# A change to a kernel

A Trainium2 kernel in raw Bass. Each change is traced through the code before it is run; then its result is given, and at the end why.

## The inputs

From the reference program:

~~~python
D_MODEL = 1024
BATCH = 1
SEQ = 1024
DEPTH = 2
GRID_W = 64
CTX_LEN = 256
HEAD_DIM = 64
RET_HEADS = D_MODEL // (2 * HEAD_DIM)
NA_HEADS = D_MODEL // (2 * HEAD_DIM)
RET_W = RET_HEADS * HEAD_DIM
NA_W = NA_HEADS * HEAD_DIM
MIX_W = RET_W + NA_W
AB_IN = 4 * RET_W + 3 * NA_W
RET_CHUNK = 128
RET_DECAY_BASE = 5.0
GN_EPS = 1e-5
NA_KH = 8
NA_KW = 16
SWA_HEADS = D_MODEL // HEAD_DIM
SWA_KV_HEADS = SWA_HEADS // 4
SWA_WINDOW = 128
SWA_BLOCK = 128
SWA_IN = (SWA_HEADS + 2 * SWA_KV_HEADS) * HEAD_DIM
ROPE_BASE = 10000.0
MOE_GROUPS = 4
MOE_EPG = 8
MOE_EXPERTS = MOE_GROUPS * MOE_EPG
MOE_TOPK = 2
MOE_FF = D_MODEL // 2
MOE_BLOCK = 128
NORM_EPS = 1e-6
NEG_INF = -1e30
kernel_name = 'hybrid_retention_natten_swa_hmoe_dit'
_drawn_inputs = setup_inputs
def setup_inputs(seed: int = 0) -> dict:
    key = jax.random.key(seed)
    ks = jax.random.split(key, 22)
    d = D_MODEL
    n_even, n_odd = (DEPTH + 1) // 2, DEPTH // 2
    nrm = lambda k, shape, s: jax.random.normal(k, shape, jnp.float32) * s
    decay = RET_DECAY_BASE + jnp.arange(RET_HEADS, dtype=jnp.float32)
    return {
        'x': nrm(ks[0], (BATCH, SEQ, d), 1.0),
        'c': nrm(ks[1], (BATCH, d), 1.0),
        'ctx': nrm(ks[2], (BATCH, CTX_LEN, d), 1.0),
        'c_ctx': nrm(ks[3], (d,), 1.0),
        'ada_w': nrm(ks[4], (DEPTH, d, 6 * d), 0.5 * d ** -0.5),
        'ada_b': nrm(ks[5], (DEPTH, 6 * d), 0.02),
        'norm_g': 1.0 + nrm(ks[6], (DEPTH, 2, d), 0.02),
        'final_g': 1.0 + nrm(ks[7], (d,), 0.02),
        'ab_w_in': nrm(ks[8], (n_even, d, AB_IN), d ** -0.5),
        'ab_w_out': nrm(ks[9], (n_even, MIX_W, d), MIX_W ** -0.5),
        'ret_decay': decay + nrm(ks[10], (n_even, 2, RET_HEADS), 0.1),
        'ret_gn': 1.0 + nrm(ks[11], (n_even, RET_W), 0.02),
        'na_rpb': nrm(ks[12], (n_even, NA_HEADS, 2 * NA_KH - 1, 2 * NA_KW - 1), 0.1),
        'swa_w_in': nrm(ks[13], (n_odd, d, SWA_IN), d ** -0.5),
        'swa_w_out': nrm(ks[14], (n_odd, SWA_HEADS * HEAD_DIM, d), (SWA_HEADS * HEAD_DIM) ** -0.5),
        'swa_sink': nrm(ks[15], (n_odd, SWA_HEADS), 0.5),
        'router_g_w': nrm(ks[16], (DEPTH, d, MOE_GROUPS), d ** -0.5),
        'router_g_b': nrm(ks[17], (DEPTH, MOE_GROUPS), 0.01),
        'router_e_w': nrm(ks[18], (DEPTH, d, MOE_EXPERTS), d ** -0.5),
        'router_e_b': nrm(ks[19], (DEPTH, MOE_EXPERTS), 0.01),
        'expert_w_gu': nrm(ks[20], (DEPTH, MOE_EXPERTS, d, 2 * MOE_FF), d ** -0.5),
        'expert_w_down': nrm(ks[21], (DEPTH, MOE_EXPERTS, MOE_FF, d), MOE_FF ** -0.5),
    }
def setup_inputs(seed=0):
    import zlib
    import numpy as np
    out = dict(_drawn_inputs(seed))
    spreads = {}
    factors = {'norm_g': 3.157,
     'final_g': 8.203,
     'ret_gn': 8.0,
     'na_rpb': 8.0,
     'swa_sink': 64.0,
     'router_g_b': 8.0,
     'router_e_b': 6.137}
    for name, (base, spread) in spreads.items():
        noise = np.random.default_rng([zlib.crc32(name.encode()), seed]).standard_normal(out[name].shape)
        drawn = base * np.exp(spread * noise) if base else spread * noise
        out[name] = __import__('jax').numpy.asarray(drawn.astype(out[name].dtype))
    for name, factor in factors.items():
        out[name] = (out[name] * factor).astype(out[name].dtype)
    return out
~~~

## The kernel

This version passes the check below. Parts that the changes do not touch are left out, as marked.

~~~python
import itertools
from contextlib import ExitStack
import numpy as np
import concourse.bass as bass
from concourse import mybir
ALU = mybir.AluOpType
ACT = mybir.ActivationFunctionType
AXX = mybir.AxisListType.X
F32 = mybir.dt.float32
I32 = mybir.dt.int32
P = 128
D = 1024
# ... lines 13 to 35 left out
C_ID, C_RF, C_RB, C_DI, C_TRI, C_ONE = 0, 128, 256, 384, 512, 640
# ... lines 37 to 44 left out
C_N = C_KEY + 32
# ... lines 46 to 106 left out
def program(nc, A, out):
    with ExitStack() as ctx:
# ... lines 109 to 116 left out
        cst = sb("cst", [P, C_N])
# ... lines 118 to 120 left out
        PS = ctx.enter_context(nc.psum_tensor("PS", [P, 8, 512], F32))
        def R(a, n):
            return ar[:, a:a + n]
        ident = cst[:, C_ID:C_ID + P]
# ... lines 125 to 253 left out
        class Moe:
# ... lines 255 to 283 left out
            def load(self, sp, i):
                x = self.pieces[i]
                if x["freed"] is not None:
                    f = self.pieces[x["freed"]]
                    sp.wait_ge(*done(f"{self.n}_" + dict(g="ga", u="gu", d="dn")[f["part"]], f["last"] + 1))
# ... lines 289 to 309 left out
        for before, after in (("ss1", "fin_ss"), ("n1_ms1", "fin_ms"), ("n1_rt1", "fin_rt"), ("xn1", "c1_xs")):
            share(("{}",), before, after, NT)
        for before, after in (("masks_in", "band_in1"), ("gain_in", "sink_in"), ("cos_in0", "cos_in1"), ("cos_in1", "fg_in")):
            share(("{}",), before, after, 16)
        for before, after in (("dec_ln", "dec_pos"), ("dec_pos", "dec_exp"), ("silu_c", "rpb_scaled")):
# ... lines 315 to 392 left out
        def ada_sp(sp):
# ... lines 394 to 396 left out
            sp.dma_start(cst[:, :], A["cst"]).then_inc(S("consts"), 16)
# ... lines 398 to 472 left out
        def ada_turn(pe, s):
# ... lines 474 to 478 left out
            for c in range(4):
                at = slice(32 * c, 32 * c + 2)
                for k in range(KC):
                    tr = nc.tensor.matmul(PS[32 * c:32 * c + 32, 4 + s, 2 * k:2 * k + 2],
                                          modrow[s][at].rearrange("s (p k) -> s k p", k=KC)[:, k, :], cst[at, C_ID + 32 * c:C_ID + 32 * c + 2],
# ... lines 484 to 509 left out
        def ada_dve(dve):
# ... lines 511 to 522 left out
            nc.vector.tensor_tensor(dec[:, 6], LGM, cst[:, C_PQ:C_PQ + 16], ALU.mult)
            nc.vector.tensor_tensor(dec[:, 7], LGM, cst[:, C_PK:C_PK + 16], ALU.mult)
            nc.vector.tensor_scalar(dec[:, 8], LGM, float(P), None, ALU.mult)
            for h in range(8):
                last = nc.vector.tensor_scalar(DM[:, h * P:h * P + P], cst[:, C_RF:C_RF + P], LGM[:, 2 * h:2 * h + 1], None, ALU.mult)
            ch(last)
            for h in range(8):
                d = DM[:, h * P:h * P + P]
                last = nc.vector.scalar_tensor_tensor(out=d, in0=cst[:, C_RB:C_RB + P], scalar=LGM[:, 2 * h + 1:2 * h + 2],
# ... lines 532 to 535 left out
            ch(nc.vector.tensor_tensor(DV, DV, bcast_mid(cst[:, C_DI:C_DI + P], 8), ALU.mult))
# ... lines 537 to 560 left out
                nc.scalar.activation(ssq[:, t:t + 1], ssq[:, t:t + 1], ACT.Sqrt).then_inc(S(f"n1_rt{l}"), 1)
            def evict(t):
                act.wait_ge(*done(f"n1_tr{l}", t + 1))
                s = 0 if t < XT else 1
                for k in range(KC // 2):
                    last = nc.scalar.activation(hT[l][:, k, t * P:t * P + P], PS[:, 2 * (t % 2) + k // 4, (k % 4) * P:(k % 4 + 1) * P],
                                                ACT.Identity, bias=colab[:, l, s, 0, k:k + 1], scale=colab[:, l, s, 1, k:k + 1])
                last.then_inc(S(f"n1_ea{l}"), 1)
            def ahead(t):
                if t < NT:
                    if l == 1:
                        act.wait_ge(*done("c0_x", t + 1))
                    squares(t)
                    root(t)
            ahead(0)
            ahead(1)
            if l == 0:
                act.wait_ge(*done("rpb_out", 16))
                act.wait_ge(*done("cols0", 2))
            else:
                act.wait_ge(*done("cols_in", 32))
            evict(0)
            def before(i):
                ahead(i + 2)
                if i + 1 < NT:
                    evict(i + 1)
                if l == 0 and i == 2 * NT:
                    for q in range(2):
                        act.wait_ge(*done(f"mod_out{q}", 16 * (ADA - 2)))
            proj_act(act, (pa, pc)[l], before=before)
        def n1_dve(dve, l):
            ch = chain(dve)
            def norm(t):
                r = ssq[:, t:t + 1]
                dve.wait_ge(*done(f"ss{l}", t + 1))
                nc.vector.tensor_scalar(r, r, 1.0 / D, EPS, ALU.mult, ALU.add).then_inc(S(f"n1_ms{l}"), 1)
                dve.wait_ge(*done(f"n1_rt{l}", t + 1))
                ch(nc.vector.reciprocal(r, r))
                if t >= 2:
                    dve.wait_ge(*done(f"n1_tr{l}", t - 1))
                nc.vector.tensor_scalar(xn[l][t % 2], n1_src(l, t), r, None, ALU.mult).then_inc(S(f"xn{l}"), 1)
            def evict(t):
                dve.wait_ge(*done(f"n1_tr{l}", t + 1))
                s = 0 if t < XT else 1
                for k in range(KC // 2, KC):
                    last = nc.vector.tensor_scalar(hT[l][:, k, t * P:t * P + P], PS[:, 2 * (t % 2) + k // 4, (k % 4) * P:(k % 4 + 1) * P],
                                                   colab[:, l, s, 1, k:k + 1], colab[:, l, s, 0, k:k + 1], ALU.mult, ALU.add)
                last.then_inc(S(f"n1_ed{l}"), 1)
            combine = cmb_tile(dve, 0)
            def ahead(t):
                if t < NT:
                    if l == 1:
                        combine(t)
                    norm(t)
            ahead(0)
            ahead(1)
            if l == 0:
                ada_evict(dve, 1)
                ada_columns(dve, 0)
                ada_columns(dve, 1)
                dve.wait_ge(*done("cols0", 2))
            else:
                dve.wait_ge(*done("cols_in", 32))
            evict(0)
            def before(i):
                ahead(i + 2)
                if i + 1 < NT:
                    evict(i + 1)
                if l == 0 and i % 2 and i < 2 * NT:
                    ada_evict(dve, 2 + i // 2)
                if i == (NT, 0)[l]:
                    dve.wait_ge(*done(f"cos_in{l}", 16))
            proj_dve(dve, (pa, pc)[l], before)
        def n1_pe(pe, l):
            def turn(t):
                pe.wait_ge(*done(f"xn{l}", t + 1))
                if t >= 2:
                    pe.wait_ge(*done(f"n1_ea{l}", t - 1))
                    pe.wait_ge(*done(f"n1_ed{l}", t - 1))
                xv = xn[l][t % 2].rearrange("p (m k) -> p k m", k=KC)
# ... lines 641 to 646 stand in the diff
                    turn(i + 1)
                if i < NT:
                    pe.wait_ge(*done(f"n1_ea{l}", i + 1))
                    pe.wait_ge(*done(f"n1_ed{l}", i + 1))
                if l == 0 and i % 2 and i < 2 * NT:
                    ada_product(pe, 2 + i // 2)
            proj_pe(pe, (pa, pc)[l], before)
        class Proj:
            def __init__(self, name, w, wring, kinds, l, before, stage=stages[TR + 2304], turned_banks=(6, 7)):
                self.stage, self.turned_banks = stage, turned_banks
                self.before = before
                self.name, self.w, self.ring, self.l = name, w, wring, l
                self.units, self.kinds = [], kinds
                n_act = n_dve = n_t = 0
                for c, (kind, col) in enumerate(kinds):
                    if kind in ("nk", "nq"):
                        for r, (at, n) in itertools.product(range(4), ((0, 512), (512, 512), (SEQ, CTX))):
                            n_act += 1
                            self.units.append(dict(c=c, kind=kind, t=3 * r + at // 512, r=r, at=at, n=n, rope=False, by_dve=False,
                                                   turned=False, j=n_t, ev=(f"{name}_ea", n_act)))
                        continue
                    for t in range(XT if kind in ("q0", "q1") else NT):
                        rope = kind in ("rk", "rq", "q0", "q1", "kv") and t < XT
                        by_dve = rope or kind == "kv"
                        turned = kind not in ("rv", "rg", "nv")
                        u = dict(c=c, kind=kind, t=t, rope=rope, by_dve=by_dve, turned=turned, j=n_t)
                        if by_dve:
                            n_dve += 1
                            u["ev"] = (f"{name}_ed", n_dve)
                        else:
                            n_act += 1
                            u["ev"] = (f"{name}_ea", n_act)
                        n_t += turned
                        self.units.append(u)
            def loaded(self, c):
                return 16 * (self.before[c % 2] + c // 2 + 1)
            def last_of(self, c):
                return max(i for i, u in enumerate(self.units) if u["c"] == c)
        pa = Proj("pa", A["ab_w_in"][0], Wring[0], [("rv", 1024), ("rk", 512), ("rq", 0), ("rg", 1536)], 0, (0, 0))
        pb = Proj("pb", A["ab_w_in"][0], Wring[0], [("nv", 3072), ("nk", 2560), ("nq", 2048)], 0, (2, 2))
        pc = Proj("pc", A["swa_w_in"][0], Wring[1], [("kv", 1024), ("q0", 0), ("q1", 512)], 1, (4, 3))
        for before, after in ((pa, pb), (pb, pc)):
            a, b = before.name, after.name
            share(("{}_mm",), a, b, len(before.units))
            share(("{}_tr", "{}_te"), a, b, sum(u["turned"] for u in before.units))
            share(("{}_ed",), a, b, sum(u["by_dve"] for u in before.units))
            share(("{}_ea",), a, b, sum(not u["by_dve"] for u in before.units))
        def proj_sp(sp, pr, chunks=None, after=None):
            for c, (kind, col) in enumerate(pr.kinds):
                if chunks is not None and c not in chunks:
                    continue
                if c >= 2:
                    sp.wait_ge(*done(f"{pr.name}_mm", pr.last_of(c - 2) + 1))
                elif after is not None:
                    sp.wait_ge(*done(f"{after.name}_mm", after.last_of(len(after.kinds) - 2 + c) + 1))
                sp.dma_start(pr.ring[c % 2], pr.w.rearrange("(p k) n -> p k n", k=KC)[:, :, col:col + 512])\
                    .then_inc(S(f"w_in{c % 2}"), 16)
        def proj_pe(pe, pr, before=None, after=None):
            n, stage, nb = pr.name, pr.stage, len(pr.turned_banks)
            def turn(u):
                sname, cnt = u["ev"]
                pe.wait_ge(*done(sname, cnt))
                if u["j"] >= nb:
                    pe.wait_ge(*done(f"{n}_te", u["j"] - nb + 1))
                st = stage[u["j"] % 2]
                for r in range(2 if u["kind"] == "kv" else 4):
                    tr = nc.tensor.transpose(PS[:, pr.turned_banks[u["j"] % nb], r * P:r * P + P], st[:, r * P:r * P + P], ident)
                if u["kind"] == "rk":
                    tr.then_inc(S(f"{n}_tr"), 1)
                    t = u["t"]
                    pe.wait_ge(*done("v2", t + 1))
                    if t >= 2:
                        pe.wait_ge(*done("kv_ev", t - 1))
                    for h in range(8):
                        q = 64 * (h % 2)
                        mm = nc.tensor.matmul(PS[q:q + 64, t % 2, (h // 2) * P:(h // 2 + 1) * P], st[:, h * 64:h * 64 + 64],
                                              v2[t % 2][:, 64 * 8 * (h % 2) + (h // 2) * P:][:, 0:P], start=True, stop=True)
                    mm.then_inc(S("kv_mm"), 1)
                else:
                    tr.then_inc(S(f"{n}_tr"), 1)
# ... lines 727 to 758 left out
        def proj_act(act, pr, before=None):
# ... lines 760 to 808 left out
        def proj_dve(dve, pr, before=None):
# ... lines 810 to 1037 left out
        def att_pe(pe, us, n):
# ... lines 1039 to 1049 left out
            def turn(i):
                for part, (at, w) in enumerate(turned_parts(us[i]["halves"][0]["n"])):
# ... lines 1052 to 1054 left out
                    for a, half in enumerate(us[i]["halves"]):
                        for c in range(half["n"] // P):
                            to = turned_at(a, half["n"]) + c * P
                            if at <= to < at + w:
                                tr = nc.tensor.transpose(turned_cols(to, P), xat[layer][2 * (i % 3) + a][:, c * P:c * P + P], ident)
# ... lines 1060 to 1102 left out
                b = 2 * (i % 3)
                ch(nc.vector.reciprocal(sums[:, b:b + 2], sums[:, b:b + 2]))
                for a, half in enumerate(us[i]["halves"]):
                    x = xat[layer][b + a][:, 0:half["n"]]
                    nc.vector.tensor_scalar(x, x, sums[:, b + a:b + a + 1], None, ALU.mult).then_inc(S(f"{n}_n"), 1)
            def leave(g):
                dve.wait_ge(*done(f"{n}_v", 2 * g + 2))
                src = PS[:, 7, 0:256].rearrange("p (r n) -> p r n", r=2)
                k, t = 2 * (g % (2 if layer == 0 else 4)), us[2 * g]["group"]
                if layer == 0 and t < XT:
                    dst = NO[:, k:k + 2, 0:SEQ].rearrange("p r (w c) -> p r c w", c=GRID_W)[:, :, 8 * t:8 * t + 8, :]
                    src = src.rearrange("p r (c w) -> p r c w", w=16)
                else:
                    dst = (NO if layer == 0 else AO)[:, k:k + 2, t * P:t * P + P]
                nc.vector.tensor_copy(dst, src).then_inc(S(f"{n}_o"), 1)
            if layer == 1:
                dve.wait_ge(*done("sink_in", 16))
                nc.vector.tensor_scalar(negs, negs, -1.0, None, ALU.mult).then_inc(S("negs"), 1)
                dve.wait_ge(*done("negs", 1))
            for i in range(len(us) + 4):
                if i >= 5 and i % 2:
                    leave((i - 5) // 2)
                if i < len(us):
                    soft(i)
                if 1 <= i <= len(us):
                    norm(i - 1)
        def att_act(act, us, n):
            layer = us[0]["layer"]
            def evict(i):
                for part, (at, w) in enumerate(turned_parts(us[i]["halves"][0]["n"])):
                    act.wait_ge(*done(f"{n}_t", 2 * i + part + 1))
                    if i >= 2 and part == 0:
                        act.wait_ge(*done(f"{n}_v", i - 1))
                    nc.scalar.activation(ptb[layer][i % 2][:, at:at + w], turned_cols(at, w), ACT.Copy).then_inc(S(f"{n}_pt"), 1)
            def exps(i):
                for a, half in enumerate(us[i]["halves"]):
                    b = 2 * (i % 3) + a
                    act.wait_ge(*done(f"{n}_bs", 2 * i + a + 1))
                    w = half["n"]
                    if us[i]["sink"] is not None:
                        act.wait_ge(*done(f"{n}_k", 2 * i + a + 1))
                        w += 1
                    x = xat[layer][b][:, 0:w]
                    nc.scalar.activation(x, x, ACT.Exp, bias=amx[:, b:b + 1], scale=-1.0, accum_out=sums[:, b:b + 1]).then_inc(S(f"{n}_e"), 1)
            for i in range(len(us) + 2):
                if i >= 2:
                    evict(i - 2)
                if i < len(us):
                    exps(i)
        def out_tiles(l):
            return ([8, 9] + list(range(XT))) if l == 0 else list(range(XT))
        def out_weights(sp, l):
            if l == 0:
                sp.dma_start(WO[l], A["ab_w_out"][0].rearrange("(k p) n -> p k n", p=P)).then_inc(S("o0_wo"), 16)
                return
            w = A["swa_w_out"][0].rearrange("(r j g d) n -> j d r g n", r=2, j=2, g=4)
            for j in range(2):
                for r in range(2):
                    sp.dma_start(WO[l][64 * j:64 * j + 64, 4 * r:4 * r + 4, :], w[j, :, r]).then_inc(S("o1_wo"), 16)
        def out_sp(sp, l):
            n = f"o{l}"
            with nc.allow_non_contiguous_dma("the router's weights, of few columns"):
                sp.dma_start(rw[:, :, 0:GRP], A["router_g_w"][l].rearrange("(k p) n -> p k n", p=P)).then_inc(S(f"{n}_w"), 16)
                sp.dma_start(rw[:, :, GRP:NLOG], A["router_e_w"][l].rearrange("(k p) n -> p k n", p=P)).then_inc(S(f"{n}_w"), 16)
            sp.dma_start(rb[:, 0:GRP], A["router_g_b"][l].partition_broadcast(P)).then_inc(S(f"{n}_w"), 16)
            sp.dma_start(rb[:, GRP:NLOG], A["router_e_b"][l].partition_broadcast(P)).then_inc(S(f"{n}_w"), 16)
            def load_rows(s):
                sp.dma_start(rows[:, 0:3, :], mod[l, s, 2 * D:5 * D].rearrange("(j n) -> j n", j=3).partition_broadcast(P))\
                    .then_inc(S(f"{n}_rows"), 16)
            if l == 0:
                load_rows(1)
                sp.dma_start(XR[:, XT:NT, :], A["ctx"][0].rearrange("(t p) n -> p t n", p=P)).then_inc(S("o0_ctx_in"), 16)
                sp.dma_start(XR[:, 0:XT, :], A["x"][0].rearrange("(t p) n -> p t n", p=P)).then_inc(S("o0_x_in"), 16)
            else:
                load_rows(0)
            moe = Moe(l)
            for i in range(3):
                moe.load(sp, i)
            for i, t in enumerate(out_tiles(l)):
                sp.wait_ge(*done(f"{n}_h2", 2 * i + 2))
# ... lines 1183 to 1188 stand in the diff
                if i >= 1:
                    pe.wait_ge(*done(f"{n}_me", i))
                for k in range(4):
                    tr = nc.tensor.transpose(PS[:, 0, k * P:k * P + P], RG[:, ts[i], k * P:k * P + P], ident)
                tr.then_inc(S(f"{n}_mt"), 1)
            def mixed(i, k):
                at = slice(ts[i] * P, ts[i] * P + P)
                if l == 1:
                    return AO[:, k, at]
                return mixT[i % 2][:, k, :] if k < 4 else NO[:, k - 4, at]
            def product(i, half):
                if l == 0:
                    pe.wait_ge(*done(f"{n}_me", i + 1))
                pe.wait_ge(*done(f"{n}_wo", 16 if l == 0 else 64))
                if i >= 1:
                    pe.wait_ge(*done(f"{n}_pe", 2 * (i - 1) + half + 1))
                for k in range(KC):
                    mm = nc.tensor.matmul(PS[:, 2 + half, :], mixed(i, k), WO[l][:, k, half * 512:half * 512 + 512],
                                          start=(k == 0), stop=(k == KC - 1))
                mm.then_inc(S(f"{n}_mm"), 1)
            def turn2(i):
                for half in range(2):
                    pe.wait_ge(*done(f"{n}_h2", 2 * i + half + 1))
                    if i >= 1:
                        pe.wait_ge(*done(f"{n}_he", 2 * (i - 1) + half + 1))
                    for k in range(4 * half, 4 * half + 4):
                        tr = nc.tensor.transpose(PS[:, 6 + half, (k % 4) * P:(k % 4 + 1) * P], h2[:, k * P:k * P + P], ident)
                    tr.then_inc(S(f"{n}_ht"), 1)
            def router(i):
                pe.wait_ge(*done(f"{n}_w", 64))
                pe.wait_ge(*done(f"{n}_he", 2 * i + 2))
                if i >= 1:
                    pe.wait_ge(*done(f"{n}_lg", i))
                for k in range(KC):
                    mm = nc.tensor.matmul(PS[:, 4, 0:NLOG], h2T[:, k, :], rw[:, k, :], start=(k == 0), stop=(k == KC - 1))
                mm.then_inc(S(f"{n}_r"), 1)
            def ranks(i):
                pe.wait_ge(*done(f"{n}_M", i + 1))
                if i >= 1:
                    pe.wait_ge(*done(f"{n}_rk", i))
                nc.tensor.matmul(PS[:, 5, 0:EXP], cst[:, C_TRI:C_TRI + P], MB, start=True, stop=False)
                nc.tensor.matmul(PS[:, 5, 0:EXP], cst[:, C_ONE:C_ONE + P], CC, start=False, stop=True).then_inc(S(f"{n}_rank"), 1)
            def places(i):
                pe.wait_ge(*done(f"{n}_pos", i + 1))
                for j in range(2):
                    mm = nc.tensor.matmul(PS[:, 1, 0:2 * EXP], onp[i % 2][j], rhs[i % 2][:, j, :],
                                          start=(i == 0 and j == 0), stop=(i == len(ts) - 1 and j == 1))
                mm.then_inc(S(f"{n}_acc"), 1)
            if l == 0:
                turn(0)
            for i in range(len(ts) + 2):
                if l == 0 and i + 1 < len(ts):
                    turn(i + 1)
                if i < len(ts):
# ... lines 1243 to 1254 stand in the diff
        def out_act(act, l):
            n, ts = f"o{l}", out_tiles(l)
            def evict_mix(i):
                act.wait_ge(*done(f"{n}_mt", i + 1))
                if i >= 2:
                    act.wait_ge(*done(f"{n}_mm", 2 * (i - 1)))
                nc.scalar.activation(mixT[i % 2].rearrange("p k n -> p (k n)"), PS[:, 0, :], ACT.Copy).then_inc(S(f"{n}_me"), 1)
            def square(i, half):
                act.wait_ge(*done(f"{n}_xh", 2 * i + half + 1))
                nc.scalar.activation(junk[:, half * 512:half * 512 + 512], XR[:, ts[i], half * 512:half * 512 + 512], ACT.Square,
                                     accum_out=hss[:, 2 * i + half:2 * i + half + 1]).then_inc(S(f"{n}_ss"), 1)
            def root(i):
                act.wait_ge(*done(f"{n}_ss", 2 * i + 2))
                act.wait_ge(*done(f"{n}_sb", i + 1))
                nc.scalar.activation(rstd[:, i:i + 1], hss[:, 2 * i + 1:2 * i + 2], ACT.Sqrt, bias=hbias[:, i:i + 1], scale=1.0 / D)\
                    .then_inc(S(f"{n}_rt"), 1)
            def evict_h2(i):
                if i >= 1:
                    act.wait_ge(*done(f"{n}_r", i))
                for half in range(2):
                    act.wait_ge(*done(f"{n}_ht", 2 * i + half + 1))
                    nc.scalar.activation(h2T[:, 4 * half:4 * half + 4, :].rearrange("p k n -> p (k n)"), PS[:, 6 + half, :], ACT.Copy)\
                        .then_inc(S(f"{n}_he"), 1)
            if l == 0:
                evict_mix(0)
                evict_mix(1)
            for i in range(len(ts)):
                square(i, 0)
                if i >= 1:
                    evict_h2(i - 1)
                square(i, 1)
                root(i)
                if l == 0 and i + 2 < len(ts):
                    evict_mix(i + 2)
            evict_h2(len(ts) - 1)
        def out_pool(pool, l):
            n, ts = f"o{l}", out_tiles(l)
            for i, t in enumerate(ts):
                pool.wait_ge(*done(f"{n}_rows", 32 if (l == 0 and i >= 2) else 16))
                for half in range(2):
                    c = slice(half * 512, half * 512 + 512)
                    pool.wait_ge(*done(f"{n}_xh", 2 * i + half + 1))
                    if i >= 1 and half == 0:
                        pool.wait_ge(*done(f"{n}_ht", 2 * i))
                        pool.wait_ge(*done(f"{n}_h2o", 16 * i))
                    nc.gpsimd.tensor_tensor(h2[:, c], XR[:, t, c], rows[:, 2, c], ALU.mult).then_inc(S(f"{n}_u"), 1)
        def out_dve(dve, l):
            n, ts = f"o{l}", out_tiles(l)
            ch = chain(dve)
            V = nc.vector
            iota, iom = cst[:, C_IO:C_IO + EXP], cst[:, C_IOM:C_IOM + EXP]
            def residual(i, half):
                t, c = ts[i], slice(half * 512, half * 512 + 512)
                dve.wait_ge(*done(f"{n}_mm", 2 * i + half + 1))
                V.tensor_tensor(tmpb[l][half], PS[:, 2 + half, :], rows[:, 0, c], ALU.mult).then_inc(S(f"{n}_pe"), 1)
                dve.wait_ge(*done(f"{n}_pe", 2 * i + half + 1))
                V.tensor_tensor(XR[:, t, c], XR[:, t, c], tmpb[l][half], ALU.add).then_inc(S(f"{n}_xh"), 1)
            def normed(i):
                dve.wait_ge(*done(f"{n}_rt", i + 1))
                r = rstd[:, i:i + 1]
                ch(V.reciprocal(r, r))
                for half in range(2):
                    c = slice(half * 512, half * 512 + 512)
                    dve.wait_ge(*done(f"{n}_u", 2 * i + half + 1))
                    V.scalar_tensor_tensor(out=h2[:, c], in0=h2[:, c], scalar=r, in1=rows[:, 1, c], op0=ALU.mult, op1=ALU.add)\
                        .then_inc(S(f"{n}_h2"), 1)
            def logits(i):
                dve.wait_ge(*done(f"{n}_r", i + 1))
                V.tensor_tensor(LG, PS[:, 4, 0:NLOG], rb, ALU.add).then_inc(S(f"{n}_lg"), 1)
                dve.wait_ge(*done(f"{n}_lg", i + 1))
            def first_max(x, width, m, e, q, c):
                ch(V.tensor_reduce(m, x, AXX, ALU.max))
                ch(V.tensor_scalar(q, x, m, -100.0, ALU.is_equal, ALU.mult))
                ch(V.tensor_tensor(c, q, iota[:, 0:width], ALU.add))
                ch(V.tensor_reduce(e, c, AXX, ALU.min))
            def choose(i):
                t = ts[i]
                e1, e2 = ej[:, 0, t:t + 1], ej[:, 1, t:t + 1]
                if i == 0:
                    ch(V.memset(CC, 0.0))
                first_max(LG[:, 0:GRP], GRP, gm, gi, eq4, c4)
                V.tensor_scalar(D4[:, t, :], LG[:, 0:GRP], gm, None, ALU.subtract)
                ch(V.tensor_scalar(eq, cst[:, C_IGM:C_IGM + EXP], gi, None, ALU.not_equal))
# ... lines 1338 to 1346 left out
            def place(i):
                t = ts[i]
# ... lines 1349 to 1357 left out
                for j, m in enumerate((M1, M2)):
                    V.tensor_scalar(onp[i % 2][j], cst[:, C_SL:C_SL + P], rj[:, j, t:t + 1], None, ALU.is_equal)
                    V.tensor_scalar(rhs[i % 2][:, j, 0:EXP], m, cst[:, C_TOK + t:C_TOK + t + 1], None, ALU.mult)
                    at = C_TOK + (j + 1) * NT + t
                    last = V.tensor_scalar(rhs[i % 2][:, j, EXP:2 * EXP], m, cst[:, at:at + 1], None, ALU.mult)
                last.then_inc(S(f"{n}_pos"), 1)
                dve.wait_ge(*done(f"{n}_pos", i + 1))
            for i, t in enumerate(ts):
# ... lines 1366 to 1378 left out
            last = len(ts) - 1
# ... lines 1380 to 1385 left out
        def slot_places(dve, ch, v, src, dst, kind, blocks, at):
# ... lines 1387 to 1390 left out
            ch(V.tensor_scalar(dmp[:, b], cst[:, C_IO:C_IO + blocks], float(P), cst[:, C_TOK:C_TOK + 1], ALU.mult, ALU.add))
# ... lines 1392 to 1397 left out
        def route_first(dve, l):
# ... lines 1399 to 1401 left out
            iota = cst[:, C_IO:C_IO + EXP]
# ... lines 1403 to 1408 left out
            ch(V.scalar_tensor_tensor(out=key, in0=cnt, scalar=float(EXP), in1=cst[:, C_KEY:C_KEY + EXP], op0=ALU.mult, op1=ALU.add))
# ... lines 1410 to 1420 left out
        def route_shift(pe, l):
            a, b, c = rank_bounds(l)
            pe.wait_ge(*done(f"r{l}_perm", 1))
            if PAIRS[l]:
                mm = nc.tensor.matmul(PS[64:128, 7, 0:a - 2], cst[:, C_ID:C_ID + 64], Vp[:, 2:a], start=True, stop=True)
            for j in range(MAINS[l]):
                mm = nc.tensor.matmul(PS[96:128, 7, 64 + j * (b - a):64 + (j + 1) * (b - a)], cst[:, C_ID + 32 * j:C_ID + 32 * j + 32],
# ... lines 1428 to 1452 left out
        def route_rest(dve, l):
# ... lines 1454 to 1473 left out
            ch(V.tensor_scalar(ci, ci, 7, None, ALU.arith_shift_right))
            ch(V.tensor_copy(t2, ci))
            ch(V.tensor_tensor_scan(cum, cst[:, C_ONE:C_ONE + EXP], t2, 0.0, ALU.mult, ALU.add))
            V.tensor_tensor(cprev, cum, t2, ALU.subtract)
            ov = OT.rearrange("p r e -> p (r e)")[:, 0:OVF * EXP].rearrange("p (b e) -> p b e", b=OVF)
            ch(V.tensor_tensor(ov, bcast_mid(cum, OVF), bcast_in(cst[:, C_IO:C_IO + OVF], EXP), ALU.is_le))
            ch(V.tensor_reduce(t1[:, 0:OVF], ov, AXX, ALU.add))
            ch(V.tensor_scalar(t1[:, 0:OVF], t1[:, 0:OVF], float(EXP - 1), None, ALU.min))
            ch(V.tensor_copy(ctl[:, 1:1 + OVF], t1[:, 0:OVF]))
            V.tensor_copy(ctl[:, 0:1], cum[:, EXP - 1:EXP]).then_inc(S(f"{n}_ctl"), 1)
        def route_act(act, l):
            n, nt = f"r{l}", tiles_of(l)
            act.wait_ge(*done(f"o{l}_M", nt))
            for a in (D4[:, 0:nt, :].rearrange("p t g -> p (t g)"), exd[:, 0:nt]):
                nc.scalar.activation(a, a, ACT.Exp).then_inc(S(f"{n}_wx"), 1)
        def weight_load(sp, l, part, e, buf):
            if part == "d":
                return sp.dma_start(buf, A["expert_w_down"][l, bass.ds(e, 1)].rearrange("e (p k) n -> p (e k n)", k=4))
            c = 0 if part == "g" else FF
            return sp.dma_start(buf.rearrange("p (k n) -> p k n", k=KC),
                                A["expert_w_gu"][l, bass.ds(e, 1)].rearrange("e (p k) n -> p (e k) n", k=KC)[:, :, c:c + FF])
        def block_product(out, lhsT, ws, k, cols, start, stop):
            for w, lo, hi in ws:
                wide = 32 if hi - lo == 96 else hi - lo
                for at, to in ((c, c + wide) for c in range(lo, hi, wide)):
                    mm = nc.tensor.matmul(out[at:to], lhsT[:, at:to], w[:, k, cols], start=start, stop=stop)
            return mm
        def rows_turned(s):
            for k in range(KC):
                tr = nc.tensor.transpose(PS[:, k // 4, (k % 4) * P:(k % 4 + 1) * P], hb[s].rearrange("p (m k) -> p k m", k=KC)[:, k, :], ident)
            return tr
        def gated_turned(s):
            for k in range(4):
                tr = nc.tensor.transpose(PS[:, 4, k * P:k * P + P], gub[s].rearrange("p (m k) -> p k m", k=4)[:, k, :], ident)
            return tr
        def gate_product(s, up, ws):
            for k in range(KC):
                mm = block_product(PS[:, 2 + up, :], hbT[s][:, k, :], ws, k, slice(0, FF), k == 0, k == KC - 1)
            return mm
        def down_product(s, ws):
            for c in range(2):
                for k in range(4):
                    mm = block_product(PS[:, 5 + c, :], guT[s][:, k, :], ws, k, slice(c * 512, c * 512 + 512), k == 0, k == 3)
            return mm
        down_out = PS[:, 5:7, :].rearrange("p b n -> p (b n)")
        def overflow(eng, l, body, first=None, last=None):
            eng.wait_ge(*done(f"r{l}_ctl", 1))
            count = eng.value_load(ctl[0:1, 0:1], min_val=0, max_val=OVF)
            with eng.If(count > 0):
                if first is not None:
                    first()
                with eng.Fori(0, OVF) as b:
                    with eng.If(count > b):
                        body(b)
                if last is not None:
                    last(count)
        def moe_pe(pe, l):
            moe, n = Moe(l), f"m{l}"
            nb = len(moe.blocks)
            def turn(b):
                pe.wait_ge(*done(f"{n}_hb{b % 2}", 16 * (b // 2 + 1)))
                if b >= 1:
                    pe.wait_ge(*done(f"{n}_hbT", b))
                rows_turned(b % 2).then_inc(S(f"{n}_tr"), 1)
            def gate(b):
                pe.wait_ge(*done(f"{n}_hbT", b + 1))
                if b >= 1:
                    pe.wait_ge(*done(f"{n}_silu", b))
                gate_product(b % 2, 0, moe.weights(pe, "g", b)).then_inc(S(f"{n}_ga"), 1)
            def up(b):
                if b >= 1:
                    pe.wait_ge(*done(f"{n}_mul", b))
                gate_product(b % 2, 1, moe.weights(pe, "u", b)).then_inc(S(f"{n}_gu"), 1)
            def turn_gu(b):
                pe.wait_ge(*done(f"{n}_mul", b + 1))
                if b >= 1:
                    pe.wait_ge(*done(f"{n}_guT", b))
                gated_turned(b % 2).then_inc(S(f"{n}_gt"), 1)
            def down(b):
                pe.wait_ge(*done(f"{n}_guT", b + 1))
# ... lines 1554 to 1560 stand in the diff
                    route_shift(pe, l)
                if b >= 1:
                    turn_gu(b - 1)
                if b + 1 < nb:
                    turn(b + 1)
                up(b)
                if b >= 1:
                    down(b - 1)
            turn_gu(nb - 1)
            down(nb - 1)
            o = f"v{l}"
            def first():
                pe.wait_ge(*done(f"{o}_dve", 1))
                pe.wait_ge(*done(f"{n}_y", nb))
                nt = tiles_of(l)
                for j in range(2):
                    for t in range(nt):
                        mm = nc.tensor.matmul(PS[:, 7, 0:2 * OVF], ovp[j][:, t, :], ovr[j][:, t, :],
                                              start=(j == 0 and t == 0), stop=(j == 1 and t == nt - 1))
                mm.then_inc(S(f"{o}_pe"), 1)
            def block(b):
                pe.wait_ge(*done(f"{o}_hb", 16 * b + 16))
                rows_turned(0).then_inc(S(f"{o}_pe"), 1)
                pe.wait_ge(*done(f"{o}_dve", 3 * b + 3))
                pe.wait_ge(*done(f"{o}_w", 48 * b + 48))
                gate_product(0, 0, [(R(piece_at[0], 4096).rearrange("p (k n) -> p k n", k=KC), 0, P)])
                gate_product(0, 1, [(R(piece_at[1], 4096).rearrange("p (k n) -> p k n", k=KC), 0, P)]).then_inc(S(f"{o}_pe"), 1)
                pe.wait_ge(*done(f"{o}_dve", 3 * b + 4))
                gated_turned(0).then_inc(S(f"{o}_pe"), 1)
                pe.wait_ge(*done(f"{o}_dve", 3 * b + 5))
                down_product(0, [(R(piece_at[2], 4096).rearrange("p (k n) -> p k n", k=4), 0, P)]).then_inc(S(f"{o}_pe"), 1)
            overflow(pe, l, block, first)
        def moe_act(act, l):
            n, nb = f"m{l}", n_blk[l]
            def silu(b):
                act.wait_ge(*done(f"{n}_ga", b + 1))
                if b >= 2:
                    act.wait_ge(*done(f"{n}_mul", b - 1))
                nc.scalar.activation(sg[b % 2], PS[:, 2, :], ACT.Silu).then_inc(S(f"{n}_silu"), 1)
            for b in range(nb):
                silu(b)
            o = f"v{l}"
            def block(b):
                act.wait_ge(*done(f"{o}_pe", 4 * b + 3))
                nc.scalar.activation(sg[0], PS[:, 2, :], ACT.Silu).then_inc(S(f"{o}_act"), 1)
            overflow(act, l, block)
            nc.scalar.activation(ssq[:, 15:16], cst[:, C_ONE:C_ONE + 1], ACT.Sqrt)
        ovm = R(SLOT0, NT * EXP).rearrange("p (t e) -> p t e", t=NT)
        ovx = R(SLOT0 + 320, NT * EXP).rearrange("p (t e) -> p t e", t=NT)
        ovs = [R(SLOT0 + 640 + 16 * i, NT) for i in range(6)]
        ovi = [R(SLOT0 + 736 + 16 * i, NT).bitcast(I32) for i in range(3)]
        ovb = R(SLOT0 + 784, NT * OVF).rearrange("p (t b) -> p t b", t=NT)
        ovp = [R(SLOT0 + 1024 + 1280 * j, NT * P).rearrange("p (t n) -> p t n", t=NT) for j in range(2)]
        ovr = [R(SLOT0 + 3584 + 400 * j, NT * 2 * OVF).rearrange("p (t b) -> p t b", t=NT) for j in range(2)]
        def overflow_places(dve, l):
            n, nt, o = f"m{l}", tiles_of(l), f"v{l}"
            ch = Chain(dve, f"{o}_chain")
            V = nc.vector
            dve.wait_ge(*done(f"{n}_dn", n_blk[l]))
            tc, tp, over, pp, bb, tmp = (a[:, 0:nt] for a in ovs)
            m, x = ovm[:, 0:nt, :], ovx[:, 0:nt, :]
            for j in range(2):
                e, r = ej[:, j, 0:nt], rj[:, j, 0:nt]
                ch(V.tensor_tensor(m, bcast_mid(cst[:, C_IOM:C_IOM + EXP], nt), bcast_in(e, EXP), ALU.is_equal))
                ch(V.tensor_tensor(x, m, bcast_mid(cap, nt), ALU.mult))
                ch(V.tensor_reduce(tc, x, AXX, ALU.add))
                ch(V.tensor_tensor(x, m, bcast_mid(cprev, nt), ALU.mult))
                ch(V.tensor_reduce(tp, x, AXX, ALU.add))
                ch(V.tensor_tensor(tc, r, tc, ALU.subtract))
                ch(V.tensor_scalar(over, tc, 0.0, None, ALU.is_ge))
                ch(V.scalar_tensor_tensor(out=tc, in0=tp, scalar=float(P), in1=tc, op0=ALU.mult, op1=ALU.add))
                ch(V.scalar_tensor_tensor(out=tc, in0=tc, scalar=1.0, in1=over, op0=ALU.add, op1=ALU.mult))
                ch(V.tensor_scalar(ovi[0][:, 0:nt], tc, -1.0, None, ALU.add))
                ch(V.tensor_scalar(ovi[1][:, 0:nt], ovi[0][:, 0:nt], 127, None, ALU.bitwise_and))
                ch(V.tensor_scalar(ovi[2][:, 0:nt], ovi[0][:, 0:nt], 7, None, ALU.arith_shift_right))
                ch(V.tensor_copy(pp, ovi[1][:, 0:nt]))
                ch(V.tensor_copy(bb, ovi[2][:, 0:nt]))
                ch(V.tensor_tensor(ovp[j][:, 0:nt, :], bcast_mid(cst[:, C_SL:C_SL + P], nt), bcast_in(pp, P), ALU.is_equal))
                ch(V.tensor_tensor(ovb[:, 0:nt, :], bcast_mid(cst[:, C_SL:C_SL + OVF], nt), bcast_in(bb, OVF), ALU.is_equal))
                for q in range(2):
                    at = C_TOK + (0 if q == 0 else j + 1) * NT
                    ch(V.tensor_tensor(ovr[j][:, 0:nt, q * OVF:q * OVF + OVF], ovb[:, 0:nt, :], bcast_in(cst[:, at:at + nt], OVF), ALU.mult))
# ... lines 1643 to 1759 left out
        def moe_sp_all(sp, l):
# ... lines 1761 to 1781 left out
            def last(count):
                sp.wait_ge(*done(f"{o}_yo", count * 16))
                with nc.allow_non_contiguous_dma("one column, so that the queue stands here until the rows have landed"):
                    sp.dma_start(okind, A["cst"][:, 0:1]).then_inc(S(f"{o}_w"), 16)
# ... lines 1786 to 1873 left out
        def _(sp):
# ... lines 1875 to 1932 left out
        def _(pe):
# ... lines 1934 to 1959 left out
        def _(act):
# ... lines 1961 to 1989 left out
        def _(dve):
# ... lines 1991 to 2020 left out
        def _(pool):
# ... lines 2022 to 2049 left out
def kernel(**inputs):
# ... lines 2051 to 2056 left out
    cst, band, rope = tables()
    for name, a in [(n, inputs[n]) for n in _INS] + [("cst", cst), ("band", band), ("rope", rope)]:
# ... lines 2059 to 2067 left out
~~~

## The check

Each version is built for the chip and then run in the instruction-level simulator with its race detector on. The run must end, and the outputs must be finite and agree with the reference within bounds. A version can fail by a data race, a semaphore race, a deadlock, NaN or inf, wrong values, a read of memory that it has not written, or a refusal by the build. The simulator fills memory that was never written with NaN and refuses most reads of bytes that still belong to an earlier tile.

## Change 1, to the kernel above

~~~diff
--- before.py
+++ after.py
@@ -641,6 +641,8 @@
                 for k in range(KC):
                     tr = nc.tensor.transpose(PS[:, 2 * (t % 2) + k // 4, (k % 4) * P:(k % 4 + 1) * P], xv[:, k, :], ident)
                 tr.then_inc(S(f"n1_tr{l}"), 1)
+            if l == 1:
+                running(18)
             turn(0)
             def before(i):
                 if i + 1 < NT:
@@ -1183,6 +1185,9 @@
                 sp.dma_start(h2d[t * P:t * P + P, :], h2).then_inc(S(f"{n}_h2o"), 16)
                 if l == 0 and i == 1:
                     load_rows(0)
+        def running(n, bank=0):
+            for _ in range(n):
+                nc.tensor.matmul(PS[:, bank, :], ident, cst[:, 0:512], start=True, stop=True)
         def out_pe(pe, l):
             n, ts = f"o{l}", out_tiles(l)
             def turn(i):
@@ -1243,12 +1248,16 @@
                     product(i, 0)
                 if 1 <= i <= len(ts):
                     turn2(i - 1)
+                if i >= len(ts):
+                    running(3)
                 if i >= 2:
                     ranks(i - 2)
                 if i < len(ts):
                     product(i, 1)
                 if 1 <= i <= len(ts):
                     router(i - 1)
+                if i == len(ts) + 1:
+                    running(1)
                 if i >= 2:
                     places(i - 2)
             nc.tensor.matmul(PS[:, 5, 64:64 + EXP], cst[:, C_ONE:C_ONE + P], CC, start=True, stop=True).then_inc(S(f"r{l}_cnt"), 1)
@@ -1554,7 +1563,9 @@
                 if b >= 1:
                     pe.wait_ge(*done(f"{n}_y", b))
                 down_product(b % 2, moe.weights(pe, "d", b)).then_inc(S(f"{n}_dn"), 1)
+            running(6)
             turn(0)
+            running(1, bank=2)
             for b in range(nb):
                 gate(b)
                 if b == 0:
~~~

### Trace

1. The diff, in order.
- Hunk 1: for `l == 1`, `running(18)` precedes the first `turn(0)` of `n1_pe`. It touches PSUM bank 0.
- Hunk 2: defines `running(n, bank=0)`. Each trip is one matmul of `ident` with `cst[:, 0:512]` into `PS[:, bank, :]`, start and stop set, no increment.
- Hunk 3: in `out_pe`, `running(3)` when `i >= len(ts)`, and `running(1)` when `i == len(ts) + 1`. Bank 0, both layers.
- Hunk 4: in `moe_pe`, `running(6)` on bank 0 before `turn(0)`, then `running(1, bank=2)` after it.
No semaphore, SBUF write or wait is added.

2. Is the operand legal? `ident` is `cst[:, C_ID:C_ID + P]`, 128 by 128. The moving side is columns 0 to 511, all inside `cst`, since C_ONE is 640 and C_N is larger. Both are F32. The output is 512 fp32 per partition, 2 KiB, exactly one bank; the Trainium skill allows TensorE to write only PSUM, at most one bank per matmul. Columns 0 to 511 hold ID, RF, RB and DI, all written by the single load `sp.dma_start(cst[:, :], A["cst"])`. TensorE already consumes `cst` in `ada_turn`, in layer 0; its wait on `consts` is in a line left out, but every call of `running` comes later. `running` stands at the same depth as `n1_pe` and `out_pe`, and the functions are called when the engine blocks run, so the name should be bound by then.

3. `out_pe`, layer 0, ten tiles. Could ACT still be reading bank 0? `turn(i)` fills bank 0, and `evict_mix` reads it, then raises `o0_me`. At trip 8, `turn(9)` is issued, after `wait me 9`. At trip 9, `product(9, 0)` waits `me >= 10`, so the last read is complete. Trips 10 and 11 issue `running(3)`; no `turn` follows. A middle trip, i = 5, adds nothing. For layer 1 there are eight tiles, and the calls fall at i = 8 and 9. Bank 0 is not written by `out_pe` there. Earlier attention readers feed AO, whose products have been consumed through `residual` to `h2`; `turn2(7)` at i = 8 waits `h2 >= 16` before `running(3)`. DVE's AO copies and the ACT evictions that fed them precede that value.

4. Do these calls damage an open accumulation group? `places` keeps one open in bank 1 from `i == 0` to the last trip. The skill confines `first_mm` to the 2 KiB bank of its output. Bank 0 is another bank, so bank 1's bits survive. `ranks` opens and closes bank 5 within one call, after `running(3)`. `router` closes bank 4, and `running(1)` after it leaves that bank alone. `r{l}_cnt` writes bank 5.

5. `moe_pe`, bank 0. Printed routing uses bank 7 in `route_shift`, which is called inside the loop after `gate(0)`, and the counts in bank 5, the places in bank 1. No printed reader of bank 0 falls between step 3 and `running(6)`; lines 1428 to 1452 are left out. `turn(0)` then writes banks 0 and 1 on the same queue; matmuls start and complete in program order, so the transposes land last. Nothing reads bank 0 before `m{l}_tr` rises.

6. `running(1, bank=2)`: could DVE still read the last product there? `residual(last, 0)` reads bank 2 and raises `o_pe`; its `xh` leads to `ss`, `rt`, `u`, then `h2`. TensorE waited for the last `h2` in `turn2(last)`. So that read had completed. Next, `gate(0)` writes bank 2 with start at k = 0, after the dummy on one queue. `silu(0)` reads only after `ga >= 1`. The dummy value is replaced, never added.

7. `n1_pe(1)`, eighteen matmuls with no wait on `xn1`. Might the layer 0 expert phase still be reading bank 0? Block nb-1 was evicted before `gate(nb-1)` passed `hbT >= nb`. On an overflow, `rows_turned(0)` is followed by `v0_dve >= 3b + 3`, and later by 3b + 5, before `down_product`. Its last reader is therefore finished. `combine` and `norm` run ahead of the transposes, but the printed parts take SBUF. `turn(0)` then overwrites bank 0 in order, and `evict(0)` waits `n1_tr1`. Both engines' reads come after that.

8. Deadlock or miscounting: the added instructions have neither wait nor increment, so no target shifts. Row tiles are full height, K = 128, as are the neighbouring transposes in these banks, so the row-tile collision does not arise.

9. Forecast: a pass. The riskiest access is the early bank 0 burst in layer 1; `pe.wait_ge(*done(f"{n}_hbT", b + 1))` in `gate` closes it. Residual doubt lies with the omitted routing lines and their banks.

Verdict before the run: it passes the check (chance of passing: 92 in 100).

### Result

The version passed the check. It also gave the right result on a Trainium2 chip.

## Why change 1 passed

A near version failed with a data race:

~~~text
PsumBankConflict: PSUM bank conflict (core 0): DVE READ(PS) and the earlier PE WRITE(PS) both use PSUM bank 0, partitions 0-31, and nothing orders them: the earlier instruction is PE instruction #2759 and engine DVE is only synchronized with PE instructions through #2758.
Prior Instruction I-6961 :  PE Matmult out=[dt.float32@PS_set:[[4096, 128], [1, 512]]] in=[dt.float32@cst_set:[[1086, 128], [1, 512]], dt.float32@cst_set:[[1086, 128], [1, 128]]] start_tensor_calc=True stop_tensor_calc=True tile_size=(128, 128) tile_position=(0, 0) 
[cut]
~~~

From that version to this one:

~~~diff
--- before.py
+++ after.py
@@ -1186,7 +1186,7 @@
                 if l == 0 and i == 1:
                     load_rows(0)
-        def running(n):
+        def running(n, bank=0):
             for _ in range(n):
-                nc.tensor.matmul(PS[:, 0, :], ident, cst[:, 0:512], start=True, stop=True)
+                nc.tensor.matmul(PS[:, bank, :], ident, cst[:, 0:512], start=True, stop=True)
         def out_pe(pe, l):
             n, ts = f"o{l}", out_tiles(l)
@@ -1566,5 +1566,5 @@
             running(6)
             turn(0)
-            running(1)
+            running(1, bank=2)
             for b in range(nb):
                 gate(b)
~~~

The fragile place is the last added line, `running(1, bank=2)`, directly after `turn(0)`. `turn` ends in `rows_turned(b % 2).then_inc(S(f"{n}_tr"), 1)`, and `rows_turned` fills banks 0 and 1. A reader released by that increment is ordered with the transposes, not with a matmul issued after them.

The near version put `running(1)` there, on bank 0. Its message shows such a matmul: moving 512 columns and stationary 128 columns of `cst`, both flags true. DVE is synchronized through #2758, while the dummy is #2759. Likely #2758 is the last transpose and the DVE read is the `hbT` eviction; that reader is not printed.

Bank 2 is safe on both sides. Before it, `residual`'s DVE reads finished before the last `h2`, which `turn2` awaited. After it, ACT first reads in `silu`, after `ga`, which `gate_product` raises later on the same TensorE queue. `gate_product` starts with `k == 0`, so the dummy values are overwritten.

The deciding rule comes from the message and the PSUM page: engines sharing a bank and quadrant need ordering, whatever the values.

The trace in hindsight. The forecast was right, and step 6 decided it: it closed bank 2 against the earlier `residual` read and the later `silu` read. Its counts, with those of step 3 (trips 8 to 11, `me >= 10`, `h2 >= 16`), recompute correctly.

Step 9 misplaces the risk: "The riskiest access is the early bank 0 burst in layer 1". The near run shows it is the matmul after `turn(0)`, behind the `m{l}_tr` increment; the trace never noted that bank 0 there would race.

Steps 2, 3, 5 and 7 rest partly on left-out lines: the `consts` wait, attention bank use, routing, `combine`, and the evictions. The pass settles those doubts for the simulator's checks; the chip run shows a right result there.

To carry over. When a TensorE matmul is added after an instruction whose increment releases another engine, check that its PSUM bank is not the one that engine then reads, and that a later increment covers the new matmul before any reader of its own bank.
